# A change to a kernel

A Trainium2 kernel in raw Bass for eight cores. Each change is traced through the code before it is run; then its result is given, and at the end why.

## The inputs

From the reference program:

~~~python
D_MODEL = 1024
BATCH = 8
SEQ = 2048
DEPTH = 1
DEC_BATCH = 128
DEC_SEQ = 4
CONV_DIM = D_MODEL
CONV_WIDTH = 31
SSM_EXPAND = 2
SSM_DIM = SSM_EXPAND * D_MODEL
SSM_HEAD_DIM = 64
SSM_HEADS = SSM_DIM // SSM_HEAD_DIM
SSM_GROUPS = 8
SSM_STATE = 128
SSM_CONV_WIDTH = 4
SSM_CHUNK = 128
SSM_XBC = SSM_DIM + 2 * SSM_GROUPS * SSM_STATE
IN_SIZES = (CONV_DIM, CONV_DIM, CONV_DIM, SSM_DIM, SSM_XBC, SSM_HEADS, D_MODEL, D_MODEL)
IN_PROJ_DIM = 3 * CONV_DIM + SSM_DIM + SSM_XBC + SSM_HEADS + 2 * D_MODEL
EPS = 1e-6
def setup_inputs(seed: int = 0) -> dict:
    key = jax.random.key(seed)
    ks = jax.random.split(key, 26)
    f32 = jnp.float32
    def nrm(k, shape, s):
        return jax.random.normal(k, shape, f32) * s
    dt0 = jnp.exp(jax.random.uniform(ks[19], (DEPTH, SSM_HEADS), f32,
                                     minval=math.log(1e-3), maxval=math.log(1e-1)))
    return {
        'x_prompt': nrm(ks[0], (BATCH, SEQ, D_MODEL), 1.0),
        'x_sample': nrm(ks[1], (DEC_BATCH, DEC_SEQ, D_MODEL), 1.0),
        'c_prompt': nrm(ks[2], (BATCH, D_MODEL), 1.0),
        'c_sample': nrm(ks[3], (DEC_BATCH, D_MODEL), 1.0),
        'state_conf_conv': nrm(ks[4], (DEPTH, DEC_BATCH, CONV_WIDTH - 1, CONV_DIM), 1.0),
        'state_ssm_conv': nrm(ks[5], (DEPTH, DEC_BATCH, SSM_CONV_WIDTH - 1, SSM_XBC), 1.0),
        'state_ssm': nrm(ks[6], (DEPTH, DEC_BATCH, SSM_HEADS, SSM_HEAD_DIM, SSM_STATE), 0.1),
        'w_ada': nrm(ks[7], (DEPTH, D_MODEL, 3 * D_MODEL), 0.1 * D_MODEL ** -0.5),
        'b_ada': nrm(ks[8], (DEPTH, 3 * D_MODEL), 0.01),
        'g_pre': 1.0 + nrm(ks[9], (DEPTH, D_MODEL), 0.01),
        'g_post': 1.0 + nrm(ks[10], (DEPTH, D_MODEL), 0.01),
        'w_in': nrm(ks[11], (DEPTH, D_MODEL, IN_PROJ_DIM), D_MODEL ** -0.5),
        'conf_dw_w': nrm(ks[12], (DEPTH, CONV_WIDTH, CONV_DIM), CONV_WIDTH ** -0.5),
        'conf_dw_b': nrm(ks[13], (DEPTH, CONV_DIM), 0.01),
        'conf_ln_g': 1.0 + nrm(ks[14], (DEPTH, CONV_DIM), 0.01),
        'conf_ln_b': nrm(ks[15], (DEPTH, CONV_DIM), 0.01),
        'w_conf_out': nrm(ks[16], (DEPTH, CONV_DIM, D_MODEL), CONV_DIM ** -0.5),
        'ssm_dw_w': nrm(ks[17], (DEPTH, SSM_CONV_WIDTH, SSM_XBC), SSM_CONV_WIDTH ** -0.5),
        'ssm_dw_b': nrm(ks[18], (DEPTH, SSM_XBC), 0.01),
        'ssm_dt_bias': dt0 + jnp.log(-jnp.expm1(-dt0)),
        'ssm_a_log': jnp.log(jax.random.uniform(ks[20], (DEPTH, SSM_HEADS), f32, minval=1.0, maxval=16.0)),
        'ssm_d': 1.0 + nrm(ks[21], (DEPTH, SSM_HEADS), 0.01),
        'ssm_norm_g': 1.0 + nrm(ks[22], (DEPTH, SSM_DIM), 0.01),
        'w_ssm_out': nrm(ks[23], (DEPTH, SSM_DIM, D_MODEL), SSM_DIM ** -0.5),
        'w_o': nrm(ks[24], (DEPTH, D_MODEL, D_MODEL), D_MODEL ** -0.5),
    }
~~~

## The kernel

This version passes the check below. Parts that the changes do not touch are left out, as marked.

~~~python
import contextlib
import numpy as np
import concourse.bass as bass
import concourse.mybir as mybir
from concourse.bass_utils import run_bass_kernel_spmd
F32 = mybir.dt.float32
BF16 = mybir.dt.bfloat16
AF = mybir.ActivationFunctionType
ALU = mybir.AluOpType
D = 1024
NCORE = 8
SEQ = 2048
# ... lines 13 to 17 left out
PC_SDW, PC_GPRE, PC_GPOST, PC_BADA, PC_LNG, PC_LNB, PC_SDWB, PC_NG = (0, 128, 136, 144, 168, 176, 184, 216)
K_ID, K_TRI, K_SUT, K_PRM, K_DTB, K_A, K_D, K_CT, K_BD, K_SAME, K_SEQ, K_N = (
    0, 128, 256, 384, 616, 648, 680, 696, 832, 896, 960, 976)
class Tally:
    def __init__(self, sem, step, known):
        self.sem, self.step, self.known, self.n, self.at = sem, step, known, 0, {}
    def up(self, *key):
        self.n += self.step
        self.at[key] = self.n
        return self.sem, self.step
# ... lines 28 to 34 left out
    def total(self):
        if self.known is None:
            return self.sem, 1
        return self.sem, max(self.known.values())
def v3(ap, a):
    return ap.rearrange("p (a b) -> p a b", a=a)
# ... lines 41 to 52 left out
def build_pass(known):
# ... lines 54 to 56 left out
    def tally(name, step=1):
        t = Tally(stack.enter_context(nc.semaphore(name)), step, None if known is None else known[name])
        tallies[name] = t
        return t
    def ring(name, n):
        return [tally("%s%d" % (name, i), 16) for i in range(n)]
    def din(name, shape):
        return nc.dram_tensor(name, list(shape), F32, kind="ExternalInput").ap()
    def dout(name, shape):
        return nc.dram_tensor(name, list(shape), F32, kind="ExternalOutput").ap()
    xp = din("xp", [SEQ, D])
    xs_in = din("xs", [64, D])
    kf = din("kf", [128, K_N])
    kb = din("kb", [128, 1408])
    w_dt = din("w_dt", [128, 8, 32])
    w_ada = din("w_ada", [12, 128, 8, 256])
    ka = din("ka", [128, 384])
    w_vg = din("w_vg", [2, 128, 8192])
    w_gt = din("w_gt", [8, 128, 1024])
    w_tc = din("w_tc", [8, 128, 2048])
    w_wg = din("w_wg", [8, 128, 6144])
    w_c1 = din("w_c1", [8, 128, 2048])
    w_c2 = din("w_c2", [8, 128, 3072])
    w_wo = din("w_wo", [2, 128, 4096])
    st_conf = din("st_conf", [16, 30, D])
    st_cs = din("st_cs", [2, 4, 32, 18, 128])
    st_xT = din("st_xT", [8, 128, 192])
    st_h = din("st_h", [16, 2048, 128])
    st_hT = din("st_hT", [8, 4, 128, 1024])
# ... lines 86 to 90 left out
    o_xtail = dout("o_xtail", [128, 96])
    o_xraw = dout("o_xraw", [8, 128, 256])
# ... lines 93 to 98 stand in the diff
        for d_ in shape[1:]:
            n *= d_
        off = (place[0] + 31) // 32 * 32
        place[0] = off + n * (4 if dtype == F32 else 2)
        assert place[0] <= 229344, (name, place[0])
        return nc.alloc_sbuf_tensor_at(name, list(shape), dtype, offset=off)[:]
    ps = [stack.enter_context(nc.psum_tensor("ps%d" % i, [128, 512], F32))[:] for i in range(8)]
    def psb(i):
        return ps[i].bitcast(BF16)
    r0 = [16512]
# ... lines 109 to 115 stand in the diff
    modT = sb("modT", [128, 24, 17], F32, r0)
    G_all = sb("G_all", [128, 8, 17], F32, r0)
    wdt = sb("wdt", [128, 8, 32], BF16, r0)
    epsb = sb("epsb", [128, 1], F32, r0)
    ssx = sb("ssx", [128, 3, 4], F32, r0)
    ssd = sb("ssd", [128, 4, 5], F32, r0)
    dts = sb("dts", [64, 6, 32], F32, r0)
    xtail = sb("xtail", [128, 8, 4, 3], F32, r0)
    yns0 = (r0[0] + 31) // 32 * 32
    yn_s = sb("yn_s", [128, 16, 64], BF16, r0)
# ... lines 126 to 132 left out
    x0 = r0[0]
# ... lines 134 to 138 left out
    dtv, ecv, cdv, dendv, ncum = (dt_all[:, i] for i in range(5))
# ... lines 140 to 145 left out
    cvb, quads = v3(KA[:, 0:256], 2), KA[:, 256:384]
    mst = sb("mst", [128, 3, 82], F32, pa)
    pa1 = [x0]
    wa = [sb("wa%d" % i, [128, 8, 256], F32, pa1) for i in range(3)]
    xt = [sb("xt%d" % i, [128, 1024], F32, pa1) for i in range(4)]
    assert pa1[0] <= x0 + 82 * 512
    pa1 = [x0 + 82 * 512]
    wv1 = sb("wv1", [128, 8192], BF16, pa1)
# ... lines 154 to 165 stand in the diff
    wgt = [sb("wgt%d" % i, [128, 1024], BF16, [RB0 + 2048 * i]) for i in range(6)]
    U5 = [sb("U5%d" % i, [128, 8, 83], BF16, [RB0 + 12288 + 1344 * i]) for i in range(2)]
# ... lines 168 to 171 left out
    assert pa2[0] <= ex0 + 8192
    wv = (wv0, wv1)
    pb = [x0]
# ... lines 175 to 177 left out
    Dg = sb("Dg", [128, 4, 4, 128], BF16, pb)
    xdt = [sb("xdt%d" % i, [128, 4, 256], BF16, pb) for i in range(2)]
# ... lines 180 to 186 stand in the diff
    HTbf = [sb("HTbf%d" % i, [128, 256], BF16, pb) for i in range(2)]
    Hd = sb("Hd", [128, 256], F32, pb)
# ... lines 189 to 232 left out
    pe_done, act_done, dve_done, pool_done = tally("pe_done"), tally("act_done"), tally("dve_done"), tally("pool_done")
    kf_in, kb_in, hist_in = tally("kf_in", 16), tally("kb_in", 16), tally("hist_in", 16)
    wada_in, x_in, w_in_ = ring("wada_in", 3), ring("x_in", 4), ring("w_in", 2)
# ... lines 236 to 245 stand in the diff
        return (i + 1) % 2 if kind == "wg" else i % 2
    def wtile(kind, i):
        return rb[slot(kind, i)][:, 0:COLS[kind]]
    def w_ready(kind, i):
        return w_in_[slot(kind, i)][kind, i]
# ... lines 251 to 257 stand in the diff
    ORDER += [("gt", j) for j in range(15, 25)] + [("stat", 0)] + [("gt", j) for j in range(25, 30)]
    for j in range(34):
        ORDER += [("ln", j)] + ([("gt", 30 + j)] if j < 10 else [])
    def ends(z):
        h, a = divmod(8 * z, 128)
# ... lines 263 to 267 left out
    def rows(i):
# ... lines 269 to 317 left out
    with nc.Block() as block:
        @block.tensor
        def _(e):
# ... lines 321 to 355 left out
            def vg(n):
# ... lines 357 to 360 left out
                if n in (0, 17):
                    e.wait_ge(*vg_in[h].total())
# ... lines 363 to 368 left out
                ins.then_inc(*pe_done.up("vg", n))
# ... lines 370 to 377 left out
            def cums():
                e.wait_ge(*dve_done["dtl"])
                e.wait_ge(*dve_done["modT", 1])
                for bank, w in ((ps[5], trib), (ps[7], onesb)):
                    e.matmul(bank, lhsT=w, rhs=dth.rearrange("p a b -> p (a b)"), start=True, stop=False)
# ... lines 383 to 388 stand in the diff
                e.wait_ge(*dve_done["ex", z])
                e.wait_ge(*act_done["ex", z])
                for j in range(8):
# ... lines 392 to 405 left out
                    elif j == 7:
                        ins.then_inc(*pe_done.up("tp", z))
# ... lines 408 to 443 left out
            for i in range(8):
                ada(i)
                if i == 3:
                    e.wait_ge(*kb_in.total())
            turn(0)
            pro(0)
            for k in range(4):
                pro(k + 1)
                for i in range(4 * k, 4 * k + 4):
                    vg(i)
                if k:
                    ada(7 + k)
            vg(16)
# ... lines 457 to 460 left out
            for kind, n in ORDER:
                if kind == "vg":
# ... lines 463 to 468 stand in the diff
                    gate(n)
                elif kind == "stat":
# ... lines 471 to 473 left out
            def item(k, u, j):
                g, s = divmod(u, 4)
                w = v3(wtile("wg", g), 8)
# ... lines 477 to 504 left out
            def xtok(u):
                e.wait_ge(*dve_done["cbm", u])
                for c in range(4):
                    for j in range(2):
# ... lines 509 to 524 stand in the diff
                if n:
                    e.wait_ge(*dve_done["ytok", n - 1])
                for h in range(4):
                    e.matmul(ps[7][:, h * 64:(h + 1) * 64], lhsT=MT[c % 2][:, h, :], rhs=xdt[u % 2][:, c, h * 64:(h + 1) * 64],
# ... lines 529 to 627 left out
            def merge(kind, dc, k):
                m = 5 * dc + k + (40 if kind == "c2" else 0)
                if k == 0:
                    e.wait_ge(*w_ready(kind, dc))
# ... lines 632 to 637 left out
                if kind == "c2" and dc == 0:
                    e.wait_ge(*(yn_in.total() if k < NB else dve_done["yn_s", 7]))
# ... lines 640 to 679 left out
        def _(e):
            e.wait_ge(*kf_in["kf"])
            e.activation(out=scT, in_=scT, func=AF.Silu).then_inc(*act_done.up("scT"))
            e.activation(out=a_bc, in_=a_bc, func=AF.Exp).then_inc(*act_done.up("a_bc"))
            e.wait_ge(*pool_done["ones"])
            def rms(k, np_):
                w = 4 if k < NB else 1
                e.wait_ge(*dve_done["ss", k])
                e.activation(out=ssx[0:np_, 1, 0:w], in_=ssx[0:np_, 0, 0:w], func=AF.Ln, bias=epsb[0:np_, :], scale=1.0 / D).then_inc(
                    *act_done.up("ln", k))
                e.wait_ge(*act_done["ln", k])
                e.activation(out=ssx[0:np_, 2, 0:w], in_=ssx[0:np_, 1, 0:w], func=AF.Exp, scale=-0.5).then_inc(*act_done.up("rs", k))
            def pro(k):
# ... lines 693 to 697 left out
                for q in range(4):
                    r = 4 * k + q
                    e.wait_ge(*pe_done["xt", k, q])
                    for kc in (2 * q, 2 * q + 1):
                        ins = e.activation(out=hT[:, kc, blk(k)], in_=psb(4 + r % 3)[:, (kc % 2) * 512:(kc % 2) * 512 + 512], func=AF.Identity,
                                           bias=modT[:, kc, 0:1], scale=G_all[:, kc, 0:1])
                    ins.then_inc(*act_done.up("hT", r))
            def glu(n):
                np_ = rows(tile(n)[1])[1]
                e.wait_ge(*pe_done["vg", n])
# ... lines 708 to 710 left out
            def spread(z):
                e.wait_ge(*tc_in[z // 4 % 2][z // 4])
                e.wait_ge(*pool_done["zero"])
                if z >= 2:
                    e.wait_ge(*pe_done["tp", z - 2])
# ... lines 716 to 737 left out
            def row(r):
                e.wait_ge(*pe_done["ada", 2 * r + 1])
                e.activation(out=modR[:, 512 * r:512 * r + 512], in_=ps[r if r < 4 else 7][0:17, :], func=AF.Copy).then_inc(*act_done.up("mr", r))
# ... lines 741 to 755 left out
            e.activation(out=dtn_s, in_=dtn_s, func=AF.Exp).then_inc(*act_done.up("dtx"))
            e.wait_ge(*act_done["dtx"])
            e.activation(out=dtv, in_=ncum, func=AF.Ln, bias=1.0)
            e.activation(out=dt_s, in_=dtn_s, func=AF.Ln, bias=1.0).then_inc(*act_done.up("dtl"))
            spread(0)
            for kind, n in ORDER:
                if kind == "vg":
                    glu(n)
                elif kind == "cq":
                    e.wait_ge(*pe_done["cq"])
                    e.activation(out=ecv, in_=v3(ps[5], 16), func=AF.Exp)
                    e.activation(out=cdv, in_=v3(ps[7], 16), func=AF.Exp)
                    e.activation(out=e_s, in_=ps[6][0:64, 32:64], func=AF.Exp).then_inc(*act_done.up("ec"))
# ... lines 769 to 774 stand in the diff
                elif kind == "gt":
                    gate(n)
                elif kind == "stat":
                    e.wait_ge(*dve_done["var"])
                    e.activation(out=mst[:, 1, :], in_=mst[:, 2, :], func=AF.Ln, bias=epsb).then_inc(*act_done.up("lnv"))
                    e.wait_ge(*act_done["lnv"])
                    e.activation(out=mst[:, 1, :], in_=mst[:, 1, :], func=AF.Exp, scale=-0.5).then_inc(*act_done.up("rstdv"))
# ... lines 782 to 784 left out
            def item(k, u, j):
# ... lines 786 to 788 left out
                if k == "p":
# ... lines 790 to 793 left out
                    e.activation(out=xpad[u % 2][:, j, 3:515], in_=bank, func=AF.Copy).then_inc(*act_done.up("ev", "p", u, j))
                elif k == "c":
                    if u >= 2 and j < 2:
                        e.wait_ge(*dve_done["t1", u - 2])
                    col = PC_SDWB + CH(g, j)
                    e.activation(out=xact[u % 2][:, j, :], in_=bank, func=AF.Silu, bias=prm[:, col:col + 1]).then_inc(
# ... lines 800 to 802 left out
                        e.wait_ge(*pool_done["yg", u - 2])
                    e.activation(out=zs[u % 2][:, j, :], in_=bank, func=AF.Silu).then_inc(*act_done.up("ev", "z", u, j))
# ... lines 805 to 817 stand in the diff
                    e.wait_ge(*pe_done["py", n - 2])
                if u % 4 == 0 and c == 0:
# ... lines 820 to 822 left out
                e.activation(out=HTbf[c % 2], in_=HT[u // 4 % 2], func=AF.Copy).then_inc(*act_done.up("HTb", n))
            def epi(u, part):
# ... lines 825 to 831 left out
                else:
# ... lines 833 to 835 left out
                    e.activation(out=rstd, in_=ps[pp_bank("pms", u, 0)], func=AF.Ln, bias=epsb, scale=1.0 / 256.0).then_inc(
                        *act_done.up("ev", "pms", u, 0))
                    e.wait_ge(*act_done["ev", "pms", u, 0])
                    e.activation(out=rstd, in_=rstd, func=AF.Exp, scale=-0.5).then_inc(*act_done.up("rstd", u))
            def step(g, k, i):
                if k == "f":
# ... lines 842 to 846 left out
                    e.activation(out=raw_s.rearrange("p a b -> p (a b)"), in_=ps[2][:, 0:256], func=AF.Copy).then_inc(*act_done.up("raw", g))
                    e.activation(out=zs_s.rearrange("p a b -> p (a b)"), in_=ps[2][:, 256:384], func=AF.Silu).then_inc(*act_done.up("zs_s", g))
                elif k == "c":
# ... lines 850 to 853 left out
                    for j in range(4):
                        col = PC_SDWB + CH(g, j)
                        ins = e.activation(out=xact_s[:, j, :], in_=ps[2][:, 64 * j:64 * j + 64], func=AF.Silu, bias=prm[:, col:col + 1])
                    ins.then_inc(*act_done.up("xact_s", g))
                elif k == "b2":
# ... lines 859 to 862 left out
                    e.activation(out=E_s.rearrange("p a b -> p (a b)"), in_=ps[2][0:64, 0:256], func=AF.Exp).then_inc(*act_done.up("E_s", g))
                    e.activation(out=cdc, in_=ps[2][:, 256:288], func=AF.Exp).then_inc(*act_done.up("cdc", g))
# ... lines 865 to 869 left out
                elif k == "ms":
# ... lines 871 to 873 left out
                    e.activation(out=rs_s, in_=ps[2][:, 0:64], func=AF.Ln, bias=epsb, scale=1.0 / 256.0).then_inc(*act_done.up("rsl", g))
                    e.wait_ge(*act_done["rsl", g])
                    e.activation(out=rs_s, in_=rs_s, func=AF.Exp, scale=-0.5).then_inc(*act_done.up("rs_s", g))
            for n in range(-1, 33):
                for s in range(8):
# ... lines 879 to 899 left out
                    if n + 1 < 32 and s == 5:
                        e.wait_ge(*pe_done["ptb", n + 1])
                        e.activation(out=Btok[(n + 1) % 2], in_=v3(psb(4)[:, 0:512], 4), func=AF.Copy).then_inc(*act_done.up("Btok", n + 1))
# ... lines 903 to 905 left out
            for m in range(80):
                if m == 45:
# ... lines 908 to 910 left out
                    for half in range(2):
                        e.wait_ge(*pe_done["gg", 2 + half])
                        e.activation(out=GGs[:, half * 512:half * 512 + 512], in_=ps[(7, 2)[half]][0:64, :], func=AF.Copy).then_inc(
# ... lines 914 to 921 left out
            for i in range(17):
# ... lines 923 to 934 left out
                e.activation(out=ssd[0:np_, i % 4, 3:4], in_=ssd[0:np_, i % 4, 2:3], func=AF.Ln, bias=epsb[0:np_, :], scale=1.0 / D).then_inc(
                    *act_done.up("oln", i))
                e.wait_ge(*act_done["oln", i])
                e.activation(out=ssd[0:np_, i % 4, 4:5], in_=ssd[0:np_, i % 4, 3:4], func=AF.Exp, scale=-0.5).then_inc(*act_done.up("ors", i))
        @block.vector
        def _(e):
# ... lines 941 to 943 left out
            e.wait_ge(*kb_in.total())
            def pro(k):
# ... lines 946 to 958 left out
                else:
# ... lines 960 to 966 left out
                    e.tensor_tensor(out=g4(st4), in0=psb(5)[:, 0:512].rearrange("p (a b c) -> p a b c", a=8, b=16),
                                    in1=G_all[:, :, 1:17].unsqueeze(3).broadcast_to([128, 8, 16, 4]), op=ALU.mult).then_inc(*dve_done.up("st4"))
                    e.wait_ge(*dve_done["st4"])
                    e.tensor_tensor(out=g4(hT[:, :, SEQ:NT]), in0=g4(st4), in1=modT[:, 0:8, 1:17].unsqueeze(3).broadcast_to([128, 8, 16, 4]),
                                    op=ALU.add).then_inc(*dve_done.up("hTs"))
# ... lines 972 to 985 left out
            def spread(z):
                e.wait_ge(*tc_in[z // 4 % 2][z // 4])
                e.wait_ge(*pool_done["zero"])
                if z >= 2:
                    e.wait_ge(*pe_done["tp", z - 2])
                for c in (0, 1):
                    r = slice(32 * c, 32 * c + 32)
                    ins = e.tensor_copy(out=Tx[z % 2][r, :, :, r], in_=Tc[z // 4 % 2][r, 8 * (z % 4):8 * (z % 4) + 8])
                ins.then_inc(*dve_done.up("ex", z))
            def conv_out(n):
                h, a = n // 22, 6 * (n % 22)
                w = min(6, 128 - a)
                e.wait_ge(*pe_done["tb", n])
# ... lines 999 to 1004 stand in the diff
                                in1=cvb[:, h:h + 1, a:a + w].broadcast_to([128, 82, w]), op=ALU.add).then_inc(*dve_done.up("tv", n))
            def moments(h, b0, b1):
# ... lines 1007 to 1027 left out
            e.tensor_tensor(out=modT[:, 0:16, :], in0=v3(ps[7][:, 0:272], 16), in1=prm[:, PC_BADA:PC_BADA + 16].unsqueeze(2).broadcast_to([128, 16, 17]),
                            op=ALU.add).then_inc(*dve_done.up("modT", 0))
            e.wait_ge(*dve_done["modT", 0])
            e.scalar_tensor_tensor(out=G_all, in0=modT[:, 8:16, :], scalar=1.0,
                                   in1=prm[:, PC_GPRE:PC_GPRE + 8].unsqueeze(2).broadcast_to([128, 8, 17]),
                                   op0=ALU.add, op1=ALU.mult).then_inc(*dve_done.up("G_all"))
# ... lines 1034 to 1039 left out
            e.tensor_tensor(out=modT[:, 16:24, :], in0=v3(ps[7][:, 272:408], 8),
                            in1=prm[:, PC_BADA + 16:PC_BADA + 24].unsqueeze(2).broadcast_to([128, 8, 17]), op=ALU.add).then_inc(
# ... lines 1042 to 1044 left out
            e.tensor_tensor(out=dtm_s, in0=ps[6][0:64, 0:32], in1=dtb_bc[0:64, :], op=ALU.add).then_inc(*dve_done.up("dtp"))
# ... lines 1046 to 1048 left out
            e.wait_ge(*act_done["dtl"])
            e.scalar_tensor_tensor(out=dtv, in0=dendv, scalar=0.0, in1=dtv, op0=ALU.max, op1=ALU.add)
            e.scalar_tensor_tensor(out=dt_s, in0=dtm_s, scalar=0.0, in1=dt_s, op0=ALU.max, op1=ALU.add).then_inc(*dve_done.up("dt"))
# ... lines 1052 to 1055 left out
            e.tensor_copy(out=dth, in_=dtav).then_inc(*dve_done.up("dth"))
            e.wait_ge(*dve_done["dth"])
            e.tensor_tensor(out=dtl, in0=dtav, in1=dth, op=ALU.subtract).then_inc(*dve_done.up("dtl"))
            spread(0)
            for kind, n in ORDER:
                if kind == "vg":
# ... lines 1062 to 1064 left out
                elif kind == "cq":
                    e.wait_ge(*act_done["ec"])
                    e.tensor_scalar(out=ncum, in0=v3(ps[5], 16), scalar1=-1.0, scalar2=None, op0=ALU.mult)
                    e.tensor_copy(out=dtm_s, in_=ps[6][0:64, 32:64]).then_inc(*dve_done.up("ncum"))
# ... lines 1069 to 1074 stand in the diff
                    for b in ends(n):
                        conv_out(b)
# ... lines 1077 to 1088 left out
                elif kind == "stat":
# ... lines 1090 to 1094 left out
                    e.scalar_tensor_tensor(out=mst[:, 2, :], in0=ps[7][:, 82:164], scalar=1.0 / 16.0, in1=mst[:, 2, :], op0=ALU.mult,
                                           op1=ALU.subtract).then_inc(*dve_done.up("var"))
                elif kind == "ln":
# ... lines 1098 to 1102 left out
            def mt(u, c):
                n = 4 * u + c
                e.wait_ge(*act_done["E", n])
# ... lines 1106 to 1113 stand in the diff
                if n:
                    e.wait_ge(*dve_done["ytok", n - 1])
# ... lines 1116 to 1119 left out
                e.tensor_tensor(out=HT[u // 4 % 2], in0=Hd, in1=ps[3][:, 0:256], op=ALU.add).then_inc(*dve_done.up("H", n))
# ... lines 1121 to 1123 left out
                e.tensor_tensor(out=ytok[u % 2][:, c, :], in0=ytmp, in1=ps[7][:, 0:256], op=ALU.add).then_inc(*dve_done.up("ytok", n))
# ... lines 1125 to 1135 left out
            def ynorm(u):
# ... lines 1137 to 1140 left out
                for j in range(2):
                    col = PC_NG + 2 * g + j
# ... lines 1143 to 1145 left out
            def step(g, k, i):
                b4 = lambda t, w: t[:, 4 * g:4 * g + 4].unsqueeze(2).broadcast_to([64, 4, w])
                if k == "x":
# ... lines 1149 to 1151 left out
                    e.tensor_tensor(out=hq(xdt_s), in0=hq(psb(2)[0:64, 0:256]), in1=b4(dt_s, 64), op=ALU.mult).then_inc(*dve_done.up("xdt_s", g))
                    e.tensor_copy(out=Bt_s, in_=psb(2)[0:64, 256:384]).then_inc(*dve_done.up("Bt_s", g))
                    e.wait_ge(*dve_done["xdt_s", g])
                    e.tensor_tensor(out=hq(xdtd_s), in0=hq(xdt_s), in1=b4(dend_s, 64), op=ALU.mult).then_inc(*dve_done.up("xdtd_s", g))
                elif k == "b1":
# ... lines 1157 to 1162 left out
                    e.tensor_tensor(out=MT_s, in0=E_s, in1=cb_s.unsqueeze(1).broadcast_to([64, 4, 64]), op=ALU.mult).then_inc(*dve_done.up("MT_s", g))
# ... lines 1164 to 1168 left out
                elif k == "Y":
                    e.wait_ge(*pe_done["Y", "s", g, i])
                    if i:
                        e.wait_ge(*dve_done["ya", g, i - 1])
                        e.tensor_tensor(out=yts, in0=yts, in1=ps[2][0:64, 0:256], op=ALU.add).then_inc(*dve_done.up("ya", g, i))
# ... lines 1174 to 1177 left out
                    if i == 3:
# ... lines 1179 to 1182 left out
                        e.tensor_tensor(out=yk, in0=yts, in1=yacc, op=ALU.add).then_inc(*dve_done.up("yk", g))
                elif k == "S":
# ... lines 1185 to 1187 left out
                    e.tensor_tensor(out=h, in0=h, in1=ps[2], op=ALU.add).then_inc(*dve_done.up("S", g, i))
# ... lines 1189 to 1198 left out
                elif k == "ms":
                    e.wait_ge(*act_done["rs_s", g])
                    for j in range(2):
                        col = PC_NG + 2 * g + j
# ... lines 1203 to 1206 left out
            for n in range(-1, 33):
                for s in range(8):
# ... lines 1209 to 1222 left out
                    if n + 1 < 32:
                        if s == 6:
                            e.wait_ge(*pe_done["pcb", n + 1])
                            if n >= 0:
                                e.wait_ge(*dve_done["MT", 4 * n + 3])
                            e.tensor_tensor(out=cbm, in0=v3(ps[4], 4), in1=tri.unsqueeze(1).broadcast_to([128, 4, 128]), op=ALU.mult).then_inc(
# ... lines 1229 to 1237 left out
            for m in range(80):
                dc, k = divmod(m % 40, 5)
                if m == 41:
# ... lines 1241 to 1244 left out
                    e.tensor_tensor(out=g4(ggr_s), in0=modT[:, 16:24, 1:17].unsqueeze(3).broadcast_to([128, 8, 16, 4]),
                                    in1=gp.unsqueeze(2).unsqueeze(3).broadcast_to([128, 8, 16, 4]), op=ALU.mult).then_inc(*dve_done.up("ggr"))
# ... lines 1247 to 1250 left out
            for i in range(17):
# ... lines 1252 to 1254 left out
                e.tensor_tensor(out=s_[:, 2:3], in0=s_[:, 0:1], in1=s_[:, 1:2], op=ALU.add).then_inc(*dve_done.up("oss", i))
# ... lines 1256 to 1264 left out
        def _(e):
            e.dma_start(out=KB, in_=kb).then_inc(*kb_in.up("kb"))
# ... lines 1267 to 1275 left out
            def fetch(kind, i):
                e.dma_start(out=wtile(kind, i), in_=SRC[kind][i]).then_inc(*w_in_[slot(kind, i)].up(kind, i))
# ... lines 1278 to 1286 left out
            def line_up(z):
# ... lines 1288 to 1290 left out
                if z >= 2:
                    e.wait_ge(*pe_done["tp", z - 2])
# ... lines 1293 to 1301 left out
            e.wait_ge(*pe_done["vg", 16])
# ... lines 1303 to 1317 left out
            e.wait_ge(*pe_done["tp", 31])
# ... lines 1319 to 1325 left out
            def taps4(g):
                for j in (2, 3, 0, 1):
# ... lines 1328 to 1330 left out
                    e.tensor_tensor(out=Dg[:, j], in0=identb.unsqueeze(1).broadcast_to([128, 4, 128]),
                                    in1=prm[:, c0_:c0_ + 97:32].unsqueeze(2).broadcast_to([128, 4, 128]), op=ALU.mult).then_inc(
# ... lines 1333 to 1352 left out
            def masked_b(g, q):
# ... lines 1354 to 1356 left out
                e.tensor_tensor(out=Bm, in0=Bt_s.unsqueeze(1).broadcast_to([64, 4, 128]),
                                in1=seqm[:, 4 * q:4 * q + 4].unsqueeze(2).broadcast_to([64, 4, 128]), op=ALU.mult).then_inc(*pool_done.up("Bm", g, q))
# ... lines 1359 to 1366 left out
            def sample(g, s, b):
                if (b, s) == (0, 0):
# ... lines 1369 to 1372 left out
                    e.tensor_copy(out=dtaB.rearrange("p j (h q) -> p (j h) q", h=2),
                                  in_=dta_s[:, 4 * g:4 * g + 4].unsqueeze(2).broadcast_to([64, 4, 64])).then_inc(*pool_done.up("R1_s", g))
# ... lines 1375 to 1381 left out
                elif (b, s) == (0, 7):
# ... lines 1383 to 1385 left out
                    e.tensor_tensor(out=Cm, in0=xact_s[:, 3, :].unsqueeze(1).broadcast_to([128, 16, 64]), in1=bmk, op=ALU.mult).then_inc(
# ... lines 1387 to 1412 left out
                    old(g + 1, 1)
            e.wait_ge(*dve_done["vt", 33])
# ... lines 1415 to 1420 stand in the diff
            for n in range(-1, 33):
                for s in range(8):
# ... lines 1423 to 1457 left out
            for dc in range(8):
                for k in range(5):
                    m = 40 + 5 * dc + k
                    e.wait_ge(*dve_done["mg", m])
                    e.tensor_tensor(out=merged[:, dc, blk(k)], in0=merged[:, dc, blk(k)], in1=sgc[m % 2][:, 0:wid(k)], op=ALU.add).then_inc(
# ... lines 1463 to 1468 left out
            for i in range(17):
# ... lines 1470 to 1472 left out
                e.tensor_tensor(out=ot[i % 4][0:np_, :], in0=ot[i % 4][0:np_, :], in1=xo[i % 4][0:np_, :], op=ALU.add).then_inc(
                    *pool_done.up("y", i))
        @block.sync
        def _(e):
# ... lines 1477 to 1484 left out
            def write_u(n):
                h, i = tile(n)
                e.wait_ge(*dve_done["u", n])
                t = ust[n % 4].rearrange("p (c g) -> p c g", c=4)
                if i < 16:
                    for q in range(4):
                        e.dma_start(out=ud[h, :, :, 4 * i + q, :].rearrange("c t g -> t c g"), in_=t[32 * q:32 * q + 32]).then_inc(
                            *ud_out[n % 4].up("ud", n))
                else:
                    if h == 0:
                        e.wait_ge(*cs_in.total())
                    for s in range(16):
                        b, t0 = seq_at(s)
                        e.dma_start(out=ud[h, :, t0:t0 + 4, b, :].rearrange("c t g -> t c g"), in_=t[4 * s:4 * s + 4]).then_inc(
                            *ud_out[n % 4].up("ud", n))
                if i >= 15:
                    dst, src = (o_up, usp[98:128, :]) if i == 15 else (o_us, usp[0:64, :])
                    e.dma_start(out=dst[:, 512 * h:512 * h + 512], in_=src).then_inc(*up_out[i - 15].up(h))
# ... lines 1503 to 1531 left out
            for n in range(8, 12):
                write_u(n)
# ... lines 1534 to 1537 left out
            for n in range(12, 17):
                write_u(n)
            written(12, 13, 14, 15)
# ... lines 1541 to 1547 stand in the diff
            read_u(1, 0)
            for n in range(30, 34):
                write_u(n)
# ... lines 1551 to 1558 left out
                    e.dma_start(out=h0f[q % 2][:, j], in_=src).then_inc(*h0f_in[q % 2].up(g, q))
            def store_h(g, q):
                e.wait_ge(*dve_done["S", g, 2 * q + 1])
# ... lines 1562 to 1568 stand in the diff
                g, b = divmod(n, 4)
                for s in range(8):
                    if n >= 2 and s == 2:
                        u = n - 2
                        e.wait_ge(*dve_done["yn", u])
                        e.dma_start(out=ynd[:, 2 * (u // 4):2 * (u // 4) + 2, blk(u % 4)], in_=ynst[u % 2]).then_inc(*yn_out[u % 2].up(u))
                    if n >= 4 and b == 0 and s == 0:
                        e.wait_ge(*dve_done["H", 16 * (g - 1) + 15])
# ... lines 1577 to 1582 stand in the diff
                    if (b, s) in ((2, 0), (2, 4), (3, 2)):
                        store_h(g, {(2, 0): 0, (2, 4): 1, (3, 2): 2}[b, s])
                    if (b, s) in ((2, 1), (2, 6)):
# ... lines 1586 to 1598 left out
            for t in [*yn_out, *ht_out, raw_out, *hs_out]:
                e.wait_ge(*t.total())
# ... lines 1601 to 1618 left out
            for t in [*up_out, xtail_out, conf_out, raw_out, *ht_out, *hs_out, *yn_out, *y_out]:
                e.wait_ge(*t.total())
# ... lines 1621 to 1625 left out
def packed_constants(inp):
# ... lines 1627 to 1630 left out
    kf[:, K_ID:K_ID + 128] = np.eye(128)
    kf[:, K_TRI:K_TRI + 128] = i[:, None] <= i[None, :]
    kf[:, K_SUT:K_SUT + 128] = i[:, None] > i[None, :]
    rows = [inp["ssm_dw_w"][0].reshape(128, 128)]
    rows += [inp[n][0].reshape(-1, 128) for n in ("g_pre", "g_post", "b_ada", "conf_ln_g", "conf_ln_b", "ssm_dw_b", "ssm_norm_g")]
    kf[:, K_PRM:K_PRM + 232] = np.concatenate(rows, axis=0).T
    kf[:, K_DTB:K_DTB + 32] = inp["ssm_dt_bias"][0]
    kf[:, K_A:K_A + 32] = inp["ssm_a_log"][0]
    kf[:, K_D:K_D + 16] = np.repeat(inp["ssm_d"][0].reshape(16, 2).T, 64, axis=0)
    kf[:64, K_BD:K_BD + 64] = same & (t[:, None] <= t[None, :])
    kf[:64, K_SAME:K_SAME + 64] = same
    kf[:64, K_SEQ:K_SEQ + 16] = t[:, None] // 4 == np.arange(16)[None, :]
    kb = np.zeros((128, 1408), np.float32)
# ... lines 1644 to 1650 stand in the diff
    f = np.ascontiguousarray
    w = inp["w_in"][0]
    def piece(cols):
        return cols.reshape(-1, 128, cols.shape[1]).transpose(1, 0, 2)
    def flat(*tiles):
        return np.concatenate([piece(t).reshape(128, -1) for t in tiles], axis=1)
    def cols(off, i, n=128):
        return w[:, off + n * i:off + n * i + n]
    kf, kb = packed_constants(inp)
# ... lines 1660 to 1725 left out
~~~

## The check

Each version is built for the chip and then run in the instruction-level simulator with its race detector on. The run must end, and the outputs must be finite and agree with the reference within bounds. A version can fail by a data race, a semaphore race, a deadlock, NaN or inf, wrong values, a read of memory that it has not written, or a refusal by the build. The simulator fills memory that was never written with NaN and refuses most reads of bytes that still belong to an earlier tile. The race detector takes semaphore waits and drains, with what follows from them, as order. Queue order serves between TensorE's matmuls and transposes, except in the row-tile case below; on another engine it does not order a compute instruction's write after an earlier compute instruction's read, whatever the distance. It also counts as data races, when nothing orders them, two engines on one PSUM bank and 32-partition quadrant, reads included; two matmuls from different row tiles of one tiling mode into one bank and quadrant; and two Pool instructions in which different Q7 cores both read or both write the same 16 partitions, the cores being counted from each operand's start partition. A wait on an engine's compute instruction covers its earlier compute instructions. Most reads of SBUF or PSUM bytes last written under another tensor's name are refused, padding included.

## Change 1, to the kernel above

~~~diff
--- before.py
+++ after.py
@@ -93,6 +93,7 @@
     o_hT = dout("o_hT", [8, 128, 256])
     o_hs = dout("o_hs", [16, 2048, 128])
     ynd = nc.dram_tensor("ynd", [128, 16, SEQ], BF16, kind="Internal").ap()
+    cumd = nc.dram_tensor("cumd", [3, 32, 16, 128], BF16, kind="Internal").ap()
     ud = nc.dram_tensor("ud", [2, 4, 32, 82, 128], BF16, kind="Internal").ap()
     def sb(name, shape, dtype, place):
         n = 1
@@ -109,7 +110,7 @@
     KF = sb("KF", [128, K_N], F32, r0)
     KB = sb("KB", [128, 1408], BF16, r0)
     identb, trib, bmk = KB[:, 0:128], KB[:, 128:256], s16(KB[:, 256:1280])
-    negm = KB[:, 1280:1408]
+    hind = KB[:, 1280:1284]
     dth = sb("dth", [128, 16, 32], BF16, r0)
     dtl = sb("dtl", [128, 16, 32], BF16, r0)
     onesb = sb("onesb", [128, 128], BF16, r0)
@@ -154,12 +155,15 @@
     ust = [sb("ust%d" % i, [128, 512], BF16, pa1) for i in range(4)]
     sgl = [sb("sgl%d" % i, [128, 512], F32, pa1) for i in range(2)]
     usp = sb("usp", [128, 512], F32, pa1)
-    dtav = sb("dtav", [128, 16, 32], F32, list(pa1))
+    pa3 = list(pa1)
+    dtav = sb("dtav", [128, 16, 32], F32, pa3)
+    cpt = sb("cpt", [128, 3, 16, 32], BF16, pa3)
+    cst = sb("cst", [128, 3, 4, 128], BF16, pa3)
     xn = sb("xn", [128, 4, 1024], BF16, pa1)
     st4 = sb("st4", [128, 8, 64], F32, list(pa1))
     xst = sb("xst", [64, 1024], F32, pa1)
     xns = sb("xns", [64, 1024], BF16, pa1)
-    assert pa1[0] <= x0 + 164 * 512
+    assert pa1[0] <= x0 + 164 * 512 and pa3[0] <= pa1[0]
     U4 = sb("U4", [128, 82, 128], BF16, [v0])
     modR = sb("modR", [17, 3072], F32, [v0 + 5 * NT * 2])
     wv0 = sb("wv0", [128, 8192], BF16, [RB0])
@@ -180,7 +184,8 @@
     xdtd = sb("xdtd", [128, 4, 256], BF16, pb)
     Btok = [sb("Btok%d" % i, [128, 4, 128], BF16, pb) for i in range(2)]
     cbm = sb("cbm", [128, 4, 128], F32, pb)
-    Et = [sb("Et%d" % i, [128, 4, 128], F32, pb) for i in range(2)]
+    RH = sb("RH", [128, 2048], BF16, pb)
+    LH = sb("LH", [128, 512], BF16, pb)
     MT = [sb("MT%d" % i, [128, 4, 128], BF16, pb) for i in range(2)]
     ytmp = sb("ytmp", [128, 256], F32, pb)
     ytok = [sb("ytok%d" % i, [128, 4, 256], BF16, pb) for i in range(2)]
@@ -236,10 +241,13 @@
     ka_in, vg_in, gt_in, tc_in = tally("ka_in", 16), ring("vg_in", 2), ring("gt_in", 6), ring("tc_in", 2)
     ud_out, u4_in, cs_in, up_out = ring("ud_out", 4), ring("u4_in", 3), tally("cs_in", 16), ring("up_out", 2)
     h0f_in, h0T_in, hs_out, yn_out = ring("h0f_in", 2), ring("h0T_in", 2), ring("hs_out", 2), ring("yn_out", 2)
+    cum_out, row_in = tally("cum_out", 16), ring("row_in", 2)
     ht_out, raw_out = ring("ht_out", 2), tally("raw_out", 16)
     xtail_out, conf_out, yn_in = tally("xtail_out", 16), tally("conf_out", 16), tally("yn_in", 16)
     xs_in_ = tally("xs_in", 16)
     xo_in, y_out = ring("xo_in", 4), ring("y_out", 4)
+    def rows15(u):
+        return slice(64 * (u % 2), 64 * (u % 2) + 15)
     SRC = {"wg": w_wg, "c1": w_c1, "c2": w_c2, "wo": w_wo}
     COLS = {"wg": 6144, "c1": 2048, "c2": 3072, "wo": 4096}
     def slot(kind, i):
@@ -251,7 +259,7 @@
     GO = (6, 7, 5, 4, 0, 1, 2, 3)
     ORDER = [("vg", 17), ("vg", 18), ("cq", 0)]
     for j in range(8):
-        ORDER += [("vg", 19 + j), ("tp", 2 * j), ("tp", 2 * j + 1)]
+        ORDER += [("vg", 19 + j), ("tp", 2 * j), ("tp", 2 * j + 1)] + ([("ct", j)] if j < 2 else [])
     ORDER += [("vg", 27 + j) for j in range(7)] + [("gt", j) for j in range(6)]
     for j in range(16):
         ORDER += [("tp", 16 + j)] + [("gt", 6 + i) for i in range(9 * j // 16, 9 * (j + 1) // 16)]
@@ -383,6 +391,17 @@
                     e.matmul(bank, lhsT=w, rhs=dtl.rearrange("p a b -> p (a b)"), start=False, stop=True)
                 e.matmul(ps[6][0:64, 32:64], lhsT=bdtri, rhs=dta_s, start=True, stop=True)
                 e.matmul(ps[6][0:64, 64:96], lhsT=samem, rhs=dta_s, start=True, stop=True).then_inc(*pe_done.up("cq"))
+            def ct(r):
+                if r == 0:
+                    e.wait_ge(*dve_done["cpt"])
+                    e.wait_ge(*act_done["ec"])
+                else:
+                    e.wait_ge(*act_done["cst", 0])
+                for p in ((0, 1), (2,))[r]:
+                    for b in range(4):
+                        a = 512 * (p % 2) + 128 * b
+                        ins = e.transpose(psb(7)[:, a:a + 128], cpt[:, p, :, 8 * b:8 * b + 8].rearrange("p i (g h) -> p g i h", g=2), identb)
+                ins.then_inc(*pe_done.up("ct", r))
             def toep(z):
                 h, a = divmod(8 * z, 128)
                 e.wait_ge(*pool_done["ul", z])
@@ -463,6 +482,8 @@
                     vg(n)
                 elif kind == "cq":
                     cums()
+                elif kind == "ct":
+                    ct(n)
                 elif kind == "tp":
                     toep(n)
                 elif kind == "gt":
@@ -509,16 +530,14 @@
                         ins = e.transpose(v3(psb(4), 4)[:, c, j * 128:(j + 1) * 128], xact[u % 2][:, j, c * 128:(c + 1) * 128], identb)
                 ins.then_inc(*pe_done.up("ptx", u))
             def seg(u, c):
-                g, s = divmod(u, 4)
-                if 4 * u + c >= 2:
-                    e.wait_ge(*act_done["E", 4 * u + c - 2])
-                e.matmul(v3(ps[5 + c % 2], 4), lhsT=identb, rhs=negm.unsqueeze(1).broadcast_to([128, 4, 128]), start=True, stop=False)
-                for h in range(4):
-                    col = slice(4 * g + h, 4 * g + h + 1)
-                    for t in (dth, dtl):
-                        ins = e.matmul(ps[5 + c % 2][:, h * 128:(h + 1) * 128], lhsT=t[:, 4 * s + c, col].broadcast_to([128, 128]), rhs=trib,
-                                       start=False, stop=(h == 3 and t is dtl))
-                ins.then_inc(*pe_done.up("seg", 4 * u + c))
+                n = 4 * u + c
+                if n >= 2:
+                    e.wait_ge(*dve_done["MT", n - 2])
+                if c == 0:
+                    e.wait_ge(*row_in[u % 2][u])
+                r = rows15(u)
+                e.matmul(ps[5 + c % 2], lhsT=LH[r, 128 * c:128 * c + 128], rhs=RH[r, 512 * c:512 * c + 512], start=True, stop=True).then_inc(
+                    *pe_done.up("seg", n))
             def back(u, c):
                 n = 4 * u + c
                 e.wait_ge(*dve_done["MT", n])
@@ -769,6 +788,11 @@
                     e.wait_ge(*dve_done["dendd"])
                     e.activation(out=dendv, in_=dendv, func=AF.Exp).then_inc(*act_done.up("dend"))
                     e.activation(out=dend_s, in_=dend_s, func=AF.Exp).then_inc(*act_done.up("dend_s"))
+                elif kind == "ct":
+                    e.wait_ge(*pe_done["ct", n])
+                    w = (1024, 512)[n]
+                    e.activation(out=cst.rearrange("p a b q -> p (a b q)")[:, 1024 * n:1024 * n + w], in_=psb(7)[:, 0:w], func=AF.Copy).then_inc(
+                        *act_done.up("cst", n))
                 elif kind == "tp":
                     if n + 1 < 32:
                         spread(n + 1)
@@ -805,13 +829,7 @@
             def decay(u, c):
                 n = 4 * u + c
                 e.wait_ge(*pe_done["seg", n])
-                if n >= 2:
-                    e.wait_ge(*dve_done["MT", n - 2])
-                g, s = divmod(u, 4)
-                for h in range(4):
-                    ins = e.activation(out=Et[c % 2][:, h, :], in_=ps[5 + c % 2][:, h * 128:(h + 1) * 128], func=AF.Exp,
-                                       bias=ncum[:, 4 * s + c, 4 * g + h:4 * g + h + 1])
-                ins.then_inc(*act_done.up("E", n))
+                e.activation(out=ps[5 + c % 2], in_=ps[5 + c % 2], func=AF.Exp).then_inc(*act_done.up("E", n))
             def state(u, c):
                 n = 4 * u + c
                 if n >= 2:
@@ -999,6 +1017,7 @@
                 if n == 0:
                     e.wait_ge(*ka_in["ka"])
                 if n == 22:
+                    e.wait_ge(*cum_out.total())
                     for t in up_out:
                         e.wait_ge(*t.total())
                 e.tensor_tensor(out=Y4[:, h, :, a:a + w], in0=ps[4 + n % 3][:, 0:82 * w].rearrange("p (g b) -> p b g", g=w),
@@ -1069,6 +1088,13 @@
                     e.wait_ge(*dve_done["ncum"])
                     e.tensor_tensor(out=dendv, in0=v3(ps[7], 16), in1=ncum, op=ALU.add)
                     e.tensor_tensor(out=dend_s, in0=ps[6][0:64, 64:96], in1=dtm_s, op=ALU.subtract).then_inc(*dve_done.up("dendd"))
+                    e.tensor_copy(out=cpt[:, 0], in_=ncum).then_inc(*dve_done.up("cp", 0))
+                    e.wait_ge(*dve_done["cp", 0])
+                    e.tensor_tensor(out=dtav, in0=ncum, in1=cpt[:, 0], op=ALU.subtract).then_inc(*dve_done.up("cr", 0))
+                    e.wait_ge(*dve_done["cr", 0])
+                    e.tensor_copy(out=cpt[:, 1], in_=dtav).then_inc(*dve_done.up("cp", 1))
+                    e.wait_ge(*dve_done["cp", 1])
+                    e.tensor_tensor(out=cpt[:, 2], in0=dtav, in1=cpt[:, 1], op=ALU.subtract).then_inc(*dve_done.up("cpt"))
                 elif kind == "tp":
                     if n + 1 < 32:
                         spread(n + 1)
@@ -1106,8 +1132,8 @@
                 e.wait_ge(*dve_done["cbm", u])
                 if n >= 2:
                     e.wait_ge(*pe_done["py", n - 2])
-                e.tensor_tensor(out=MT[c % 2], in0=Et[c % 2], in1=cbm[:, c:c + 1, :].broadcast_to([128, 4, 128]), op=ALU.mult).then_inc(
-                    *dve_done.up("MT", n))
+                e.scalar_tensor_tensor(out=MT[c % 2], in0=v3(ps[5 + c % 2], 4), scalar=1.0, in1=cbm[:, c:c + 1, :].broadcast_to([128, 4, 128]),
+                                       op0=ALU.min, op1=ALU.mult).then_inc(*dve_done.up("MT", n))
             def back(u, c):
                 n = 4 * u + c
                 e.wait_ge(*pe_done["py", n])
@@ -1415,6 +1441,10 @@
             e.wait_ge(*act_done["dend_s"])
             zero_state(0)
             taps4(0)
+            e.memset(LH, -1.0)
+            for c in range(4):
+                ins = e.tensor_copy(out=v3(RH[:, 512 * c:512 * c + 512], 4), in_=hind.unsqueeze(2).broadcast_to([128, 4, 128]))
+            ins.then_inc(*pool_done.up("rows"))
             e.dma_start(out=hist_s.rearrange("p a b c -> p (a b c)"), in_=st_xT[0]).then_inc(*hist_in.up(0))
             old(0, 0)
             old(0, 1)
@@ -1541,7 +1571,12 @@
             read_u(0, 1)
             written(16)
             read_u(0, 2)
-            for n in range(17, 30):
+            for n in range(17, 22):
+                write_u(n)
+            e.wait_ge(*act_done["cst", 1])
+            for p in range(3):
+                e.dma_start(out=cumd[p].rearrange("(b u) r q -> (u r) b q", b=4), in_=cst[:, p]).then_inc(*cum_out.up(p))
+            for n in range(22, 30):
                 write_u(n)
             written(26, 27, 28, 29)
             read_u(1, 2)
@@ -1562,7 +1597,18 @@
                 for j in range(2):
                     dst = o_hs[4 * q:4 * q + 4, 256 * g + 128 * j:256 * g + 128 * j + 128, :].rearrange("b p n -> p b n")
                     e.dma_start(out=dst, in_=h0f[q % 2][:, j]).then_inc(*hs_out[q % 2].up(g, q))
+            def load_rows(u):
+                if u >= 2:
+                    e.wait_ge(*pe_done["seg", 4 * (u - 2) + 3])
+                a = 64 * (u % 2)
+                for p in range(3):
+                    e.dma_start(out=v3(LH[a + 4 * p:a + 4 * p + 4, :], 4), in_=cumd[p, u].rearrange("(c h) q -> h c q", c=4)).then_inc(
+                        *row_in[u % 2].up(u))
+                e.dma_start(out=RH[a + 12:a + 15, :], in_=cumd[:, u].rearrange("p r q -> p (r q)")).then_inc(*row_in[u % 2].up(u))
             e.wait_ge(*dve_done["vt", 33])
+            e.wait_ge(*pool_done["rows"])
+            load_rows(0)
+            load_rows(1)
             load_h(0, 0)
             load_h(0, 1)
             for n in range(0, 33):
@@ -1577,6 +1623,8 @@
                         e.dma_start(out=o_hT[g - 1], in_=HT[(g - 1) % 2]).then_inc(*ht_out[(g - 1) % 2].up(g - 1))
                     if n == 32:
                         continue
+                    if s == 3 and 1 <= n < 31:
+                        load_rows(n + 1)
                     if (b, s) == (0, 5):
                         e.wait_ge(*act_done["raw", g])
                         e.dma_start(out=o_xraw[g], in_=raw_s.rearrange("p a b -> p (a b)")).then_inc(*raw_out.up("raw", g))
@@ -1644,7 +1692,7 @@
     kb[:, 0:128] = np.eye(128)
     kb[:, 128:256] = i[:, None] <= i[None, :]
     kb[:, 256:1280] = (np.arange(16)[:, None] == t[None, :] // 4).reshape(1, 1024)
-    kb[:, 1280:1408] = -1e30 * (i[:, None] > i[None, :])
+    kb[:, 1280:1284] = (i[:, None] % 64 < 12) & (i[:, None] % 4 == np.arange(4)[None, :])
     return kf, kb
 def make_in_maps(inputs):
     inp = {n: np.asarray(a, dtype=np.float32) for n, a in inputs.items()}
~~~

### Trace

1. Diff in order.
- `cumd`, a DRAM scratch [3,32,16,128] bf16, is added.
- `negm` becomes `hind`, KB columns 1280:1284.
- `dtav`, `cpt` and `cst` are placed at `pa3`, over `xn`.
- `Et` (2 × 2048 B) becomes `RH` (4096 B) and `LH` (1024 B).
- Semaphores `cum_out` and `row_in0/1` are added, with `rows15`.
- ORDER gains ("ct",0) after tp 1 and ("ct",1) after tp 3.
- PE: `ct` transposes into bank 7; `seg` becomes one 15-row matmul into bank 5 or 6.
- ACT: `ct` copies to `cst`; `decay` runs Exp in place in PSUM.
- DVE: bf16 split of `ncum`; `conv_out(22)` waits for `cum_out`; `mt` reads PSUM with a min.
- Pool: fills LH and RH.
- Sync: stores `cumd`; `load_rows` reads it.
- Host: the `hind` pattern.

2. Space. After `usp`, pa3 takes 2048 + 3·16·32·2 = 3072 + 3·4·128·2 = 3072, which is 8192 B. `xn` alone takes 4·1024·2 = 8192 B, so `pa3[0] <= pa1[0]` holds. In pb the growth is 4096 + 1024 − 4096 = 1024 B. The lines that give pb's total are left out.

3. Do `cpt` and `cst` overwrite live `xn` bytes? DVE reaches the split only after `act_done["ec"]`, which follows `pe_done["cq"]`. PE issued the prologue's transposes before that, and a wait on an engine's compute instruction covers its earlier compute instructions. The new write of `dtav` follows the older read by `dtl`: `cums` waits for `dve_done["dtl"]`, and DVE waits for ec, which follows cq. That write-after-read is ordered by semaphores.

4. The split. `cp 0`, `cr 0` and `cp 1` each stand before the instruction that reads the result. Three bf16 parts hold about 24 bits. `cpt` signals after `dendd`, so `ct(0)` overwrites bank 7 after DVE's read of `ps[7]` for `dendv`, and `act_done["ec"]` covers ACT's `cdv` read. Closed.

5. The transposes. The input is [128, 2, 16, 4], with strides 4, 32 and 1 elements: three free dimensions and 128 columns. The output is bf16, the input's dtype. Row = 64g + 4i + h with i = 4s + c, so row = 16(4g+s) + (4c+h). r=0 fills bf16 columns 0:1024 of bank 7 (2 KiB); r=1 fills 0:512 after `act_done["cst", 0]`. ACT writes cst columns 0:1024 and 1024:1536, which is all of it.

6. Can a later writer of bank 7 race ACT's read for cst 1? The banks of `gate` are left out, but later vg work on PE must recycle its banks behind ACT's `glu`, and ACT's `glu(21)` comes after ct 1 in ORDER. The recycling waits themselves are left out. `stat` uses bank 7 far later. No fault is visible.

7. The store. `cumd[p].rearrange("(b u) r q -> (u r) b q", b=4)` sends row 16u'+r, block b to unit 8b+u'. Head 8b+4g+h belongs to group 2b+g, so unit = 4(2b+g)+s = 8b+u'. It agrees. The sync queue stops at cst 1 after `write_u(21)`. ct 1 stands before vg 21 in ORDER and needs only U4 of half 0, read earlier, so no cycle forms. `cum_out.total()` is 48, the sum of three DMAs.

8. Is cst or cpt overwritten too soon by Y4's second half? `conv_out(22)` is its first writer and waits for `cum_out`, which follows cst 1, which follows the transposes. Closed by that wait.

9. `load_rows`. Sync waits for `dve_done["vt", 33]`; DVE passed the `cum_out` wait before it, so the DRAM read follows the write. `pool_done["rows"]` is on the last RH copy and covers the LH memset. The rows agree: LH row a+4p+h holds part p of head h for columns 128c+q; RH row a+4p+h is one in block h, since `i % 64 < 12` and `i % 4 == h`; RH rows 12 to 14 receive columns 128(4c+h)+q; LH rows 12 to 14 stay at −1. The matmul gives ncum[key] − ncum[t] = cum[t] − cum[key], as before without the mask.

10. The ring. Units 0 and 1 are preloaded; n=1 loads unit 2 after seg 3; n=16 loads 17 after seg 63; n=30 loads 31 after seg 119. Each load adds 64 to its parity's semaphore. The first wait is for 64, the next for 128, and the next load's increments follow a PE matmul that followed the wait. No increments mix.

11. Row tiles. Even units start at partition 0 and odd units at 64, both writing banks 5 and 6. Are two row tiles unordered in one bank? seg 4 (row 64, bank 5) follows seg 2 (row 0, bank 5): `e.wait_ge(*dve_done["MT", n - 2])` requires MT 2, which waits for E 2, which waits for seg 2. The same holds at seg 124 against 122. Segs 0 and 1 follow `row_in`, hence vt 33. Closed.

12. Banks 5 and 6 between engines. PE writes, ACT rewrites in place after seg n, DVE reads after E n, PE returns after MT n. ACT's removed wait on MT n−2 is implied by seg n. The last reader is MT 127, and PE's `back(31,3)` waits for it before the merges.

13. Does the new wait stall PE? seg n+2 needs MT n, which needs cbm u and py n−2. cbm of unit n+1 is made at s=6 of iteration n, so it is ready for seg(u,2). The PE order of `seg` against `back` is left out; a cycle would need seg about four chunks ahead of back, or a DVE step before `mt` that waits for a later PE step. Nothing printed shows either.

14. Unmasked exponents. For key > t the argument is positive. With dt near 0.1, a near 10 and 127 steps it passes 88, so Exp gives +inf in PSUM in some heads. `op0=ALU.min` with 1.0 turns inf into 1, then the multiply by `cbm`, already zeroed by `tri`, gives 0. No inf·0 forms. For key ≤ t the exponent is at most 0 up to about 1e-4, so the min costs nothing. The check asks for finite outputs; an inf that lives only in PSUM would matter only if intermediates were tested too.

15. Legality. DVE has one PSUM input (fp32) and one SBUF input; ACT writes fp32 to PSUM; the matmul has 512 columns in one bank, K=15 at partition 0 or 64. The Trainium skill's PSUM page allows each of these. Pool touches only SBUF, starting at partition 0. The sync DMAs are bf16 to bf16.

16. Weighing. No certain fault stands. The riskiest new access is DVE's read of the exponentials in banks 5 and 6, closed against PE by the wait on MT n−2 and against inf by the min. The remaining doubts are the transient inf, the unseen PE order and the 1 KiB in pb. The forecast is that the version passes.

Verdict before the run: it passes the check (chance of passing: 70 in 100).

### Result

The version was refused by the build.

~~~text
AssertionError: matmul: the stationary operand (lhsT) lowers to [[1536, 128], [4, 2], [32, 16], [1, 4]], which must be a [K, M] pattern with exactly one free dimension (got 4 dims including the partition dim); slice or rearrange lhsT so its free dims merge (the compiler back end: "RHS AP can only have one free dimension")
  line 1671, in build_nc: _, known = build_pass(None)
  line 327, in build_pass: @block.tensor
  line 486, in _: ct(n)
  line 403, in ct: ins = e.transpose(psb(7)[:, a:a + 128], cpt[:, p, :, 8 * b:8 * b + 8].rearrange("p i (g h) -> p g i h", g=2), identb)
~~~

## Trying a fix

The build refuses the stationary operand of `e.transpose` in `ct`. The change declares `cpt` as [128, 3, 16, 32], so one part is 512 elements and a partition row is 1536, the message's first step. `rearrange("p i (g h) -> p g i h", g=2)` of eight heads gives steps 4, 32 and 1 with counts 2, 16 and 4. No neighbouring pair merges, while lhsT may have one free dimension. Step 5 counted these three dimensions and let them pass. A repair has to supply the same 128 columns, in the order g, i, h, as one contiguous run, because the store to `cumd` relies on row 64g+4i+h. Storing `cpt` as [128, 3, 8, 16, 4] does this, with the reordering moved into the three DVE writes. The new `seg` operand `LH[r, 128 * c:128 * c + 128]` already has one free dimension.

~~~diff
--- before.py
+++ after.py
@@ -158,5 +158,6 @@
     pa3 = list(pa1)
     dtav = sb("dtav", [128, 16, 32], F32, pa3)
-    cpt = sb("cpt", [128, 3, 16, 32], BF16, pa3)
+    cpt = sb("cpt", [128, 3, 8, 16, 4], BF16, pa3)
+    cpv = [cpt[:, p].rearrange("p g i h -> p i g h") for p in range(3)]
     cst = sb("cst", [128, 3, 4, 128], BF16, pa3)
     xn = sb("xn", [128, 4, 1024], BF16, pa1)
@@ -401,5 +402,5 @@
                     for b in range(4):
                         a = 512 * (p % 2) + 128 * b
-                        ins = e.transpose(psb(7)[:, a:a + 128], cpt[:, p, :, 8 * b:8 * b + 8].rearrange("p i (g h) -> p g i h", g=2), identb)
+                        ins = e.transpose(psb(7)[:, a:a + 128], cpt[:, p, 2 * b:2 * b + 2].rearrange("p g i h -> p (g i h)"), identb)
                 ins.then_inc(*pe_done.up("ct", r))
             def toep(z):
@@ -1089,11 +1090,12 @@
                     e.tensor_tensor(out=dendv, in0=v3(ps[7], 16), in1=ncum, op=ALU.add)
                     e.tensor_tensor(out=dend_s, in0=ps[6][0:64, 64:96], in1=dtm_s, op=ALU.subtract).then_inc(*dve_done.up("dendd"))
-                    e.tensor_copy(out=cpt[:, 0], in_=ncum).then_inc(*dve_done.up("cp", 0))
+                    ncum4, dtav4 = (t.rearrange("p i (g h) -> p i g h", g=8) for t in (ncum, dtav))
+                    e.tensor_copy(out=cpv[0], in_=ncum4).then_inc(*dve_done.up("cp", 0))
                     e.wait_ge(*dve_done["cp", 0])
-                    e.tensor_tensor(out=dtav, in0=ncum, in1=cpt[:, 0], op=ALU.subtract).then_inc(*dve_done.up("cr", 0))
+                    e.tensor_tensor(out=dtav4, in0=ncum4, in1=cpv[0], op=ALU.subtract).then_inc(*dve_done.up("cr", 0))
                     e.wait_ge(*dve_done["cr", 0])
-                    e.tensor_copy(out=cpt[:, 1], in_=dtav).then_inc(*dve_done.up("cp", 1))
+                    e.tensor_copy(out=cpv[1], in_=dtav4).then_inc(*dve_done.up("cp", 1))
                     e.wait_ge(*dve_done["cp", 1])
-                    e.tensor_tensor(out=cpt[:, 2], in0=dtav, in1=cpt[:, 1], op=ALU.subtract).then_inc(*dve_done.up("cpt"))
+                    e.tensor_tensor(out=cpv[2], in0=dtav4, in1=cpv[1], op=ALU.subtract).then_inc(*dve_done.up("cpt"))
                 elif kind == "tp":
                     if n + 1 < 32:
~~~

Two neighbouring groups of `cpt` are now 128 contiguous elements, so the stationary operand merges to one free dimension with the same column order. The bytes, semaphores and `cumd` rows stay as they were. The DVE operands have at most three free dimensions, as the kernel's `G_all` broadcast already has. What the refusal may still hide is the transient infinity in PSUM, the unprinted order of `seg` and `back`, other users of bank 7 and the extra 1 KiB in pb. Chance of passing: 72 in 100.

The patched version produced NaN or inf.

~~~text
NonfiniteError: dt.float32@ps5_set:[[512, 128], [1, 512]]_acted has 2329 nonfinite elements, 3.55377197265625%
~~~

### A second try, on top of the first

The first fault is gone: the build now passes, and a second one that it hid shows. The message names an `_acted` result on `ps5`, [128, 512]: 2329 of 65536 elements are nonfinite. In `decay`, `Exp` writes bank 5 or 6 in place. The change dropped `negm`, so for key > t the argument cum[t] − cum[key] is positive and overflows past about 88, as step 14 worked out. The count is no multiple of 128, which fits corners of head blocks and not whole bad rows or columns. `op0=ALU.min` comes only afterwards, and the simulator already refuses the infinity in PSUM. A repair has to bound the argument before `Exp`. Since exp(min(x, 0)) = exp(−relu(−x)), ACT can do it alone. A clamp on DVE would make `decay` wait for a DVE order that is largely unprinted.

~~~diff
--- before.py
+++ after.py
@@ -831,5 +831,7 @@
                 n = 4 * u + c
                 e.wait_ge(*pe_done["seg", n])
-                e.activation(out=ps[5 + c % 2], in_=ps[5 + c % 2], func=AF.Exp).then_inc(*act_done.up("E", n))
+                e.activation(out=ps[5 + c % 2], in_=ps[5 + c % 2], func=AF.Relu, scale=-1.0).then_inc(*act_done.up("neg", n))
+                e.wait_ge(*act_done["neg", n])
+                e.activation(out=ps[5 + c % 2], in_=ps[5 + c % 2], func=AF.Exp, scale=-1.0).then_inc(*act_done.up("E", n))
             def state(u, c):
                 n = 4 * u + c
~~~

After the first pass every element is finite and at least 0, so `Exp` with scale −1 lies between 0 and 1. Causal entries keep their value, and `cbm` zeroes the rest. The wait on `neg` orders the two in-place ACT passes, and no other engine gains a wait, so no cycle can form. DVE still waits for `E`. What remains is a later fault that the stop hid, such as the row tiles, the `cumd` rows or precision. Chance of passing: 80 in 100.

The patched version passed the check.

The first run got past the refusal of `lhsT` and stopped at nonfinite values. The last run confirms both patches together against the check; the patched version was not run on a chip. Both cure their faults for the check. The second gives up the single in-place ACT pass of `decay` for two passes and a wait, and leaves `op0=ALU.min` without work. By the code, the `min` would already have turned an infinity into 1 and `cbm` would have made that 0, so the second patch removes a value that the check refuses and is not shown to change any output. That the 2329 elements are infinities and lie in corners is inferred, for the message gives neither kind nor positions; the run with the bounded argument agrees with it. The first try asked for more than the build does: one free dimension would do, and a contiguous run in the order g, i, h is one way to meet that while the store to `cumd` stays as it is.

## Why change 1 failed

The first rule comes from the build: outside DoubleRow, a matmul's stationary operand may have exactly one free dimension once the dimensions that can merge have merged, and in a transpose the data are that operand. Before the change the printed operands kept to it, such as the slices of `xact` in `xtok` and the one-column `broadcast_to([128, 128])` in `seg`.

The second rule comes from the first try's run: the simulator refuses a nonfinite result of an activation even where it lands in PSUM and a later instruction would bound it. Before the change `negm` added −1e30 to the entries with key > t ahead of `Exp`, so they came out as 0. The change took that mask out and put the `min` behind `Exp`, which is too late for this rule.

The build refuses the failing version, so nothing of it runs.

On a chip. The build refuses this version, so no program exists and nothing reaches a chip.

The trace in hindsight. Step 5 went wrong. It wrote "strides 4, 32 and 1 elements: three free dimensions and 128 columns" and passed on to row order. It never asked which operand of the matmul the transposed data becomes, or whether that operand must merge to one free dimension.

Step 15 lists operands under "Legality" and omits those of the new `e.transpose` altogether. It also credits the PSUM page with K=15 at partitions 0 and 64; the start partitions 0/32/64/96 are on the TensorE page.

Step 14 worked out the overflow rightly and named the condition on which it would matter, "only if intermediates were tested too". The first try's run showed that they are. Step 16 then called the access closed "against inf by the min", though the min bounds only what VectorE computes after its read and not what ScalarE has written. The patched version bounds the argument before `Exp`.

To carry over. When a change adds a PE transpose or matmul whose stationary operand is a rearranged slice, write out its [step, count] list and check that the free dimensions merge into one. If they do not, the permutation can go into the instruction that writes the buffer. When a mask moves from before an `Exp` to after it, bound the argument as well: the check can refuse an intermediate infinity that never reaches an output.
